# A change to a kernel

A Trainium2 kernel in Tile for eight cores. Each change is traced through the code before it is run; then its result is given, and at the end why.

## The reference

~~~python
import math
import jax, jax.numpy as jnp
from jax import lax
import numpy as np
D_MODEL = 1024
BATCH = 1
SEQ = 1024
DEPTH = 2
N_A = max(1, DEPTH // 2)
N_B = DEPTH - N_A
D_CONV = D_MODEL
CONV_K = 3
N_HEADS = 16
HEAD_DIM = D_MODEL // N_HEADS
D_ATTN = N_HEADS * HEAD_DIM
Q_BLOCK = 128
EPS = 1e-6
kernel_name = "yoco_shortconv_stickbreaking_adaln"
def rmsnorm(x, g):
    xf = x.astype(jnp.float32)
    y = xf * lax.rsqrt(jnp.mean(xf * xf, axis=-1, keepdims=True) + EPS)
    return (y * g.astype(jnp.float32)).astype(x.dtype)
def modulation(c, w, b, n):
    m = jax.nn.silu(c) @ w + b
    return jnp.split(m, n, axis=-1)
def modulated_norm(x, g, shift, scale):
    return rmsnorm(x, g) * (1.0 + scale[:, None, :]) + shift[:, None, :]
def causal_dwconv(u, w):
    return lax.conv_general_dilated(
        u, w[:, None, :].astype(u.dtype), window_strides=(1,),
        padding=[(CONV_K - 1, 0)], dimension_numbers=("NWC", "WIO", "NWC"),
        feature_group_count=u.shape[-1])
def short_conv_layer(x, c, mod_w, mod_b, norm_g, w_in, conv_w, w_out):
    shift, scale, gate = modulation(c, mod_w, mod_b, 3)
    h = modulated_norm(x, norm_g, shift, scale)
    proj = h @ w_in
    b_gate, c_gate, u, z = jnp.split(proj, 4, axis=-1)
    y = b_gate * causal_dwconv(c_gate * u, conv_w)
    y = y * jax.nn.silu(z)
    return x + gate[:, None, :] * (y @ w_out)
def stick_breaking_attention(q, k, v):
    seq = q.shape[2]
    inv_sqrt_d = 1.0 / math.sqrt(q.shape[-1])
    outs = []
    for i in range(seq // Q_BLOCK):
        q0 = i * Q_BLOCK
        kend = q0 + Q_BLOCK
        qb = q[:, :, q0:kend].astype(jnp.float32)
        kb = k[:, :, :kend].astype(jnp.float32)
        vb = v[:, :, :kend]
        z = jnp.einsum('bhqd,bhkd->bhqk', qb, kb) * inv_sqrt_d
        qpos = q0 + jnp.arange(Q_BLOCK)[:, None]
        kpos = jnp.arange(kend)[None, :]
        mask = kpos < qpos
        log_beta = jax.nn.log_sigmoid(z)
        log_1m_beta = jnp.where(mask, log_beta - z, 0.0)
        suffix = lax.cumsum(log_1m_beta, axis=3, reverse=True) - log_1m_beta
        a = jnp.where(mask, jnp.exp(log_beta + suffix), 0.0)
        outs.append(jnp.einsum('bhqk,bhkd->bhqd', a.astype(vb.dtype), vb))
    return jnp.concatenate(outs, axis=2)
def split_heads(t):
    b, s, _ = t.shape
    return t.reshape(b, s, N_HEADS, HEAD_DIM).transpose(0, 2, 1, 3)
def stick_breaking_layer(x, c, k, v, mod_w, mod_b, norm_g, w_qz, w_out):
    shift, scale, gate = modulation(c, mod_w, mod_b, 3)
    h = modulated_norm(x, norm_g, shift, scale)
    proj = h @ w_qz
    q, z = jnp.split(proj, 2, axis=-1)
    o = stick_breaking_attention(split_heads(q), k, v)
    b, _, s, _ = o.shape
    o = o.transpose(0, 2, 1, 3).reshape(b, s, D_ATTN)
    o = o * jax.nn.silu(z)
    return x + gate[:, None, :] * (o @ w_out)
def setup_float32(seed: int = 0) -> dict:
    key = jax.random.key(0)
    ks = jax.random.split(key, 20)
    D = D_MODEL
    nrm = lambda k, shape, s: jax.random.normal(k, shape, jnp.float32) * s
    return {
        "x": nrm(ks[0], (BATCH, SEQ, D), 1.0),
        "c": nrm(ks[1], (BATCH, D), 1.0),
        "a_mod_w": nrm(ks[2], (N_A, D, 3 * D), 0.02),
        "a_mod_b": nrm(ks[3], (N_A, 3 * D), 0.01),
        "a_norm_g": 1.0 + nrm(ks[4], (N_A, D), 0.02),
        "a_w_in": nrm(ks[5], (N_A, D, 4 * D_CONV), D ** -0.5),
        "a_conv_w": nrm(ks[6], (N_A, CONV_K, D_CONV), CONV_K ** -0.5),
        "a_w_out": nrm(ks[7], (N_A, D_CONV, D), D_CONV ** -0.5),
        "kv_mod_w": nrm(ks[8], (D, 2 * D), 0.02),
        "kv_mod_b": nrm(ks[9], (2 * D,), 0.01),
        "kv_norm_g": 1.0 + nrm(ks[10], (D,), 0.02),
        "w_kv": nrm(ks[11], (D, 2 * D_ATTN), D ** -0.5),
        "b_mod_w": nrm(ks[12], (N_B, D, 3 * D), 0.02),
        "b_mod_b": nrm(ks[13], (N_B, 3 * D), 0.01),
        "b_norm_g": 1.0 + nrm(ks[14], (N_B, D), 0.02),
        "b_w_qz": nrm(ks[15], (N_B, D, 2 * D_ATTN), D ** -0.5),
        "b_w_out": nrm(ks[16], (N_B, D_ATTN, D), D_ATTN ** -0.5),
        "final_norm_g": 1.0 + nrm(ks[17], (D,), 0.02),
    }
def reference_float32(x, c, a_mod_w, a_mod_b, a_norm_g, a_w_in, a_conv_w, a_w_out,
              kv_mod_w, kv_mod_b, kv_norm_g, w_kv,
              b_mod_w, b_mod_b, b_norm_g, b_w_qz, b_w_out, final_norm_g):
    k = v = None
    for layer in range(DEPTH):
        if layer < N_A:
            x = short_conv_layer(x, c, a_mod_w[layer], a_mod_b[layer], a_norm_g[layer],
                                 a_w_in[layer], a_conv_w[layer], a_w_out[layer])
        else:
            if layer == N_A:
                kv_shift, kv_scale = modulation(c, kv_mod_w, kv_mod_b, 2)
                hkv = modulated_norm(x, kv_norm_g, kv_shift, kv_scale)
                k_flat, v_flat = jnp.split(hkv @ w_kv, 2, axis=-1)
                k, v = split_heads(k_flat), split_heads(v_flat)
            j = layer - N_A
            x = stick_breaking_layer(x, c, k, v, b_mod_w[j], b_mod_b[j], b_norm_g[j],
                                     b_w_qz[j], b_w_out[j])
    return rmsnorm(x, final_norm_g)
_drawn_inputs = setup_float32
def setup_float32(seed=0):
    import zlib
    import numpy as np
    out = dict(_drawn_inputs(seed))
    spreads = {}
    factors = {'a_mod_b': 3.91,
     'a_norm_g': 3.72,
     'kv_mod_b': 8.0,
     'kv_norm_g': 8.0,
     'b_mod_b': 8.0,
     'b_norm_g': 8.0,
     'final_norm_g': 2.885}
    for name, (base, spread) in spreads.items():
        noise = np.random.default_rng([zlib.crc32(name.encode()), seed]).standard_normal(out[name].shape)
        drawn = base * np.exp(spread * noise) if base else spread * noise
        out[name] = __import__('jax').numpy.asarray(drawn.astype(out[name].dtype))
    for name, factor in factors.items():
        out[name] = (out[name] * factor).astype(out[name].dtype)
    return out
def setup_inputs():
    return {k: jnp.asarray(v).astype(jnp.bfloat16) for k, v in setup_float32(0).items()}
def reference(**inputs):
    out = reference_float32(**{k: v.astype(jnp.float32) for k, v in inputs.items()})
    return jax.tree.map(lambda v: v.astype(jnp.bfloat16), out)
~~~

## The kernel

This version passes the check below. Parts that the changes do not touch are left out, as marked.

~~~python
from concourse import mybir, bass
AF = mybir.ActivationFunctionType
OP = mybir.AluOpType
AX = mybir.AxisListType
bf = mybir.dt.bfloat16
f16 = mybir.dt.float16
f32 = mybir.dt.float32
RG = [list(range(8))]
EPS = 1e-6
def input_shard_spec():
    ax = ("core_a", "core_b", "hbm")
    return {
# ... lines 13 to 19 left out
def kernel(tc, ins, outs):
    nc = tc.nc
    ins = {k: t[tuple(slice(None) for _ in t.shape)] for k, t in ins.items()}
    PS = bass.MemoryType.PSUM
    with (
        tc.tile_pool(name="sb", bufs=1) as sb,
        tc.tile_pool(name="wk", bufs=2) as wk,
        tc.tile_pool(name="pbig", bufs=2, space=PS) as pbig,
        tc.tile_pool(name="pt", bufs=2, space=PS) as pt,
        tc.tile_pool(name="pm", bufs=1, space=PS) as pmm,
        tc.manual_schedule(),
    ):
        x = ins["x"][0]
        out = outs[0][0]
        queue = []
        def bulk(dst, src, depth=3):
            d = nc.sync.dma_start(out=dst, in_=src)
            if len(queue) >= depth:
                tc.add_manual_dep(
                    d.ins, queue[-depth].ins.name,
                    mybir.DependencyInfo(mybir.DependencyClass.Sync, mybir.DependencyReason.DATA),
                    reason="bounds the transfers in flight",
                )
            queue.append(d)
            return d
# ... lines 45 to 56 left out
        nc.scalar.dma_start(out=vecs[0:8, :], in_=rows8(ins["c"][0]))
        bmoda = sb.tile([1, 384], bf, name="bmoda")
        nc.scalar.dma_start(out=bmoda[:], in_=ins["a_mod_b"])
        nc.scalar.dma_start(out=vecs[8:16, :], in_=rows8(ins["a_norm_g"][0]))
        wam = sb.tile([128, 8, 384], bf, name="wam", tag="s6")
        amw = kxn(ins["a_mod_w"][0])
        for k0, k1 in ((0, 3), (3, 6), (6, 8)):
            bulk(wam[:, k0:k1], amw[:, k0:k1])
# ... lines 65 to 67 left out
        xtt = sb.tile([128, 4, 1024], bf, name="xtt", tag="s8x")
        xh = sb.tile([4, 1024], bf, name="xh")
        def load_x(s, j):
            bulk(xtt[:, 2 * s + j, :], x[bass.ds(hh * 256 + (512 * s + 128 * j), 128), :])
        wins = [sb.tile([128, 8, 2, 256], bf, name=f"win{i}", tag=("s8a", "s8b")[i]) for i in range(2)]
        winv = ins["a_w_in"][0].rearrange("(a p) (g c) -> p a g c", p=128, g=4)
        def load_win(i, j):
            src = (2, 1, 3, 0)[2 * i + j]
            for k0 in (0, 4):
                bulk(wins[i][:, k0:k0 + 4, j], winv[:, k0:k0 + 4, src, bass.ds(g4 * 256, 256)])
        load_x(0, 0)
        load_x(0, 1)
        load_win(0, 0)
        load_win(0, 1)
        load_x(1, 0)
        load_x(1, 1)
        nc.sync.dma_start(out=xh[0:2, :], in_=x[bass.ds(hh * 254, 2), :])
        nc.sync.dma_start(out=xh[2:4, :], in_=x[bass.ds(hh * 256 + 510, 2), :])
        cwr = sb.tile([3, 256], bf, name="cwr")
        nc.sync.dma_start(out=cwr[:], in_=ins["a_conv_w"][0][:, bass.ds(g4 * 256, 256)])
        load_win(1, 0)
        load_win(1, 1)
        wkm = sb.tile([128, 8, 640], bf, name="wkm")
        kmw = kxn(ins["kv_mod_w"])
        bmw = kxn(ins["b_mod_w"][0])
        nc.sync.dma_start(out=vecs2[0:8, :], in_=rows8(ins["kv_norm_g"]))
        nc.sync.dma_start(out=vecs2[8:16, :], in_=rows8(ins["b_norm_g"][0]))
        bmodb = sb.tile([1, 640], bf, name="bmodb")
        nc.sync.dma_start(out=bmodb[:, 0:256], in_=ins["kv_mod_b"].unsqueeze(0))
        nc.sync.dma_start(out=bmodb[:, 256:640], in_=ins["b_mod_b"])
        for k0 in (0, 4):
            bulk(wkm[:, k0:k0 + 4, 0:256], kmw[:, k0:k0 + 4])
        for k0, k1 in ((0, 3), (3, 6), (6, 8)):
            bulk(wkm[:, k0:k1, 256:640], bmw[:, k0:k1])
# ... lines 102 to 108 stand in the diff
                bulk(wao[:, k0:k0 + 4, o * 256:(o + 1) * 256], aow[:, k0:k0 + 4, o * 256:(o + 1) * 256])
        wp = sb.tile([128, 8, 4, 128], bf, name="wp")
        wqv = ins["b_w_qz"][0].rearrange("(a p) (g c) -> p a g c", p=128, g=2)
        wkv = ins["w_kv"].rearrange("(a p) (g c) -> p a g c", p=128, g=2)
        for g in (2, 0, 3, 1):
# ... lines 114 to 121 stand in the diff
                out=gfin[c * 32:(c + 1) * 32, :],
                in_=ins["final_norm_g"][c * 256:(c + 1) * 256].unsqueeze(0).broadcast_to([32, 256]),
            )
        ident = sb.tile([128, 128], bf, name="ident")
        nc.gpsimd.memset(ident[:], 0.0)
        nc.gpsimd.affine_select(
            out=ident[:], in_=ident[:], compare_op=OP.not_equal, fill=1.0, base=0,
            pattern=[[-1, 128]], channel_multiplier=1,
        )
        identh = sb.tile([128, 128], f16, name="identh")
        nc.gpsimd.tensor_copy(identh[:], ident[:])
        mneg = sb.tile([128, 128], bf, name="mneg")
        nc.gpsimd.memset(mneg[:], 0.0)
        nc.gpsimd.affine_select(
            out=mneg[:], in_=mneg[:], compare_op=OP.is_ge, fill=-1e30, base=-1,
            pattern=[[-1, 128]], channel_multiplier=1,
        )
        mhalf = sb.tile([128, 1], f32, name="mhalf")
        nc.gpsimd.memset(mhalf[:], -0.5)
        ones = sb.tile([128, 128], f32, name="ones")
        nc.gpsimd.memset(ones[:], 1.0)
        onesq = sb.tile([128, 128], bf, name="onesq")
        nc.gpsimd.memset(onesq[:], 1.0)
        onesb = sb.tile([128, 2], bf, name="onesb")
        nc.gpsimd.memset(onesb[:, 0:1], 1.0)
        nc.gpsimd.memset(onesb[:, 1:2], 0.0)
        zero1 = sb.tile([128, 1], f32, name="zero1")
        nc.gpsimd.memset(zero1[:], 0.0)
        quad = sb.tile([128, 4, 32], f32, name="quad")
        nc.gpsimd.tensor_tensor(quad[:, 0], ident[:, 0:32], ident[:, 32:64], OP.add)
        nc.gpsimd.tensor_tensor(quad[:, 1], ident[:, 64:96], ident[:, 96:128], OP.add)
        nc.gpsimd.tensor_tensor(quad[:, 0], quad[:, 0], quad[:, 1], OP.add)
        for c in range(1, 4):
            nc.gpsimd.tensor_copy(quad[:, c], quad[:, 0])
        def keep_warm(n):
            ps = pmm.tile([128, 512], f32, name="mm")
            for _ in range(n):
                nc.tensor.matmul(ps[:], ident[:], idle[:], start=True, stop=True)
# ... lines 160 to 162 left out
        def rstd_of(ssq, n, name):
            ms = wk.tile([n, 1], f32, name=f"ms{name}")
            nc.vector.tensor_scalar(ms[:], ssq, 1.0 / 1024, EPS, op0=OP.mult, op1=OP.add)
            r = wk.tile([n, 1], f32, name=f"r{name}")
            nc.gpsimd.tensor_tensor(r[:], ms[:], mhalf[0:n, :], OP.pow)
            return r
        def hilo(src, shape, name):
            hl = sb.tile([*shape, 2], bf, name=name)
            nc.vector.tensor_copy(hl[..., 0], src)
            nc.vector.tensor_tensor(hl[..., 1], src, hl[..., 0], OP.subtract)
            return hl
        def interleave(*gens):
            gens = list(gens)
            while gens:
                gens = [g for g in gens if next(g, g) is not g]
        def exchange(dst, src, **kw):
            with tc.collective(replica_groups=RG, shared_outs=[dst], sems=1, **kw) as cc:
                (recv,) = cc.sems
                inc = cc.remote_dma_broadcast_einops(dst, src, remote_sem=recv, rearrange="R p S f -> S p R f")
                cc.wait_inc(recv, inc, acquire=[dst])
        def opened(dst, **kw):
            cm = tc.collective(replica_groups=RG, shared_outs=[dst], sems=1, **kw)
            cc = cm.__enter__()
            def send(src, **pattern):
                (recv,) = cc.sems
                inc = cc.remote_dma_broadcast_einops(dst, src, remote_sem=recv, **pattern)
                cc.wait_inc(recv, inc, acquire=[dst])
                cm.__exit__(None, None, None)
            return send
        GATHER = dict(repeat="R p f -> S p R f")
        SCATTER = dict(rearrange="R p S f -> S p R f")
        def gather(dst, src, **kw):
            with tc.collective(replica_groups=RG, shared_outs=[dst], sems=1, **kw) as cc:
                (recv,) = cc.sems
                inc = cc.remote_dma_broadcast_einops(dst, src, remote_sem=recv, repeat="R p f -> S p R f")
                cc.wait_inc(recv, inc, acquire=[dst])
        vc = sb.tile([128, 38], f32, name="vc")
        fl = sb.tile([128, 1], f32, name="fl")
        nc.vector.tensor_copy(fl[:], flags[:, bass.ds(vid, 1)])
        keep_warm(5)
        pv = pt.tile([128, 64], bf, name="t")
        nc.tensor.transpose(pv[:, 0:8], vecs[0:8, :], ident[0:8, 0:8])
        sc = sb.tile([128, 8], f32, name="sc")
        nc.scalar.activation(sc[:], pv[:, 0:8], AF.Silu)
        sc2 = hilo(sc[:], [128, 8], "sc2")
        keep_warm(3)
        def modulate(w, nblk, bias, name, **kw):
            every = sb.tile([128, 8, nblk], f32, name=name + "_all")
            send = opened(every[:], **kw)
            ps = pt.tile([128, nblk, 2], f32, name="t")
            for j in range(nblk):
                for k in range(8):
                    nc.tensor.matmul(ps[:, j, :], w[:, k, j * 128:(j + 1) * 128], sc2[:, k, :], start=(k == 0), stop=False)
                nc.tensor.matmul(
                    ps[:, j, :], bias[0:1, j * 128:(j + 1) * 128], onesb[0:1, :], start=False, stop=True
                )
            m = sb.tile([128, nblk], f32, name=name)
            nc.vector.tensor_reduce(m[:], ps[:], axis=AX.X, op=OP.add)
            send(m[:], **GATHER)
            return every
        moda = modulate(wam, 3, bmoda, "moda")[:].rearrange("p r j -> p (r j)")
# ... lines 224 to 230 stand in the diff
            nc.scalar.activation(junk[:], rows, AF.Square, accum_out=ssq[:])
            r = wk.tile([n, 1], f32, name="rx")
            nc.gpsimd.tensor_scalar(r[:], ssq[:], 1024 * EPS, None, op0=OP.add)
            nc.gpsimd.tensor_tensor(r[:], r[:], mhalf[0:n, :], OP.pow)
            xn = wk.tile([n, 1024], bf, name="xn")
            nc.vector.tensor_scalar(xn[:], rows, r[:], 32.0, op0=OP.mult, op1=OP.mult)
            return xn
        def modulated(dst, src, k):
            if k < 4:
                nc.scalar.activation(dst, src, AF.Identity, scale=gsa[:, k:k + 1], bias=sha[:, k:k + 1])
            else:
                nc.vector.tensor_scalar(dst, src, gsa[:, k:k + 1], sha[:, k:k + 1], op0=OP.mult, op1=OP.add)
        def transposed_x(p, xn):
            for k in range(8):
                nc.tensor.transpose(p[:, k], xn[:, k * 128:(k + 1) * 128], ident[:])
        xoT = sb.tile([128, 8, 128], bf, name="xoT")
        cwd = sb.tile([128, 6, 128], bf, name="cwd")
        cu = sb.tile([128, 2, 2, 258], bf, name="cu")
        x1T = [sb.tile([128, 8, 64], f32, name=f"x1T{h}") for h in range(2)]
        yrs = [sb.tile([128, 8, 2, 32], bf, name=f"yr{h}") for h in range(2)]
        x1hl = []
        xall = [sb.tile([128, 8, 8, 64], bf, name=f"xall{h}") for h in range(2)]
        def proj_a(ps, i, js, s):
            for cb in range(2):
                for n, k in enumerate((4, 0, 5, 1, 6, 2, 7, 3)):
                    for j in js:
                        nc.tensor.matmul(
                            ps[:, j, cb * 256:cb * 256 + 256], wins[i][:, k, j, cb * 128:cb * 128 + 128],
                            hT[:, k, 4 + s * 256:260 + s * 256], start=(n == 0), stop=(n == 7),
                        )
        def halo():
            ph = pmm.tile([128, 2, 2, 4], f32, name="po")
            for j in range(2):
                for cb in range(2):
                    for k in range(8):
                        nc.tensor.matmul(
                            ph[:, j, cb, :], wins[0][:, k, j, cb * 128:cb * 128 + 128], hT[:, k, 0:4],
# ... lines 268 to 272 left out
            nc.vector.tensor_tensor(ch[:], ph[:, 1], uh[:], OP.mult)
            nc.vector.tensor_scalar(cu[:, 0, :, 0:2], ch[:, :, 0:2], fl[:], None, op0=OP.mult)
            nc.vector.tensor_copy(cu[:, 1, :, 0:2], ch[:, :, 2:4])
        def conv(s, sz):
            pc = pmm.tile([128, 512], f32, name=("mm", "po")[s])
# ... lines 278 to 282 left out
            csz = wk.tile([128, 512], f32, name="csz")
            nc.vector.tensor_tensor(csz[:], pc[:], sz[:], OP.mult)
            return csz
        def gated_c(s, p1):
            u = wk.tile([128, 512], f32, name="u")
            nc.scalar.copy(u[:], p1[:, 0])
            nc.vector.tensor_tensor(
                cu[:, s, :, 2:258], p1[:, 1].rearrange("p (a b) -> p a b", a=2), u[:].rearrange("p (a b) -> p a b", a=2), OP.mult
            )
        def silu_z(p2):
            sz = wk.tile([128, 512], f32, name="sz")
            nc.scalar.activation(sz[:], p2[:, 0], AF.Silu)
            return sz
        def send_y(s, p2, csz, send):
            y = wk.tile([128, 8, 2, 32], bf, name="y", tag="k1")
            nc.vector.tensor_tensor(
                y[:], p2[:, 1].rearrange("p (c S t) -> p S c t", c=2, S=8), csz[:].rearrange("p (c S t) -> p S c t", c=2, S=8), OP.mult
            )
            send(y[:].rearrange("p r c t -> p r (c t)"), **SCATTER)
        def open_y(s):
            return opened(yrs[s][:].rearrange("p r c t -> p r (c t)"), stream=f"y{s}")
        def out_a(px, s, half):
            yr = yrs[s]
            for o in range(4):
                for k in range(8):
                    nc.tensor.matmul(
                        px[:, o, :], wao[:, k, (half * 4 + o) * 128:(half * 4 + o + 1) * 128],
                        yr[:].rearrange("p (a g) c t -> p g c a t", a=2)[:, k // 2, k % 2], start=(k == 0), stop=(k == 7)
                    )
        sqs = [sb.tile([128, 8, 64], bf, name=f"sq{s}") for s in range(2)]
        def residual(px, s, half):
            o = slice(half * 4, half * 4 + 4)
            x1 = x1T[s]
            nc.vector.tensor_tensor(x1[:, o], px[:], gatea[:, o].unsqueeze(2).broadcast_to([128, 4, 64]), OP.mult)
            nc.vector.tensor_tensor(x1[:, o], x1[:, o], xoT[:, o, s * 64:(s + 1) * 64], OP.add)
            nc.scalar.activation(sqs[s][:, o], x1[:, o], AF.Square)
        def rstd_1(s):
            pss = pbig.tile([64, 1], f32, name="big")
            for k in range(8):
                nc.tensor.matmul(pss[:], sqs[s][:, k, :], onesb[:, 0:1], start=(k == 0), stop=(k == 7))
            return rstd_of(pss[:], 64, "1")
        def spread(r):
            dg = wk.tile([64, 64], f32, name="dg")
            nc.vector.tensor_scalar(dg[:], ident[0:64, 0:64], r[:], None, op0=OP.mult)
# ... lines 327 to 335 stand in the diff
        keep_warm(5)
        p0a = pt.tile([128, 4, 256], bf, name="t")
        p0b = pt.tile([128, 4, 256], bf, name="t")
        xn0 = normed(xtt[:, 0, :], 128)
        xn1 = normed(xtt[:, 1, :], 128)
        pv2 = pmm.tile([128, 64], bf, name="po")
        nc.tensor.transpose(pv2[:, 0:16], vecs[0:16, :], ident[0:16, 0:16])
        nc.vector.tensor_copy(vc[:, 8:16], pv2[:, 8:16])
        for j, xn in ((0, xn0), (1, xn1)):
            for k in (4, 0, 5, 1, 6, 2, 7, 3):
                p = p0a if k < 4 else p0b
                nc.tensor.transpose(p[:, k % 4, j * 128:j * 128 + 128], xn[:, k * 128:(k + 1) * 128], ident[:])
        keep_warm(3)
        nc.vector.scalar_tensor_tensor(gsa[:], moda[:, 8:16], 1.0, vc[:, 8:16], OP.add, OP.mult)
        for k in range(8):
            modulated(hT[:, k, 4:260], (p0a if k < 4 else p0b)[:, k % 4, :], k)
        xn2 = normed(xtt[:, 2, :], 128)
        xn3 = normed(xtt[:, 3, :], 128)
        xnh = normed(xh[:], 4)
        p1 = pbig.tile([128, 2, 512], f32, name="big")
        proj_a(p1, 0, (0, 1), 0)
        gated_c(0, p1)
        p2 = pt.tile([128, 8, 128], bf, name="t")
        transposed_x(p2, xn2)
        p3 = pt.tile([128, 8, 128], bf, name="t")
        transposed_x(p3, xn3)
        ph = pmm.tile([128, 8, 4], bf, name="po")
        for k in range(8):
            nc.tensor.transpose(ph[:, k, :], xnh[:, k * 128:(k + 1) * 128], ident[0:4, 0:4])
        hh1 = sb.tile([128, 8, 4], f32, name="hh1")
        nc.vector.tensor_tensor(hh1[:], ph[:], gsa[:].unsqueeze(2).broadcast_to([128, 8, 4]), OP.mult)
        nc.vector.tensor_tensor(hT[:, :, 0:4], hh1[:], sha.unsqueeze(2).broadcast_to([128, 8, 4]), OP.add)
        pv3 = pmm.tile([128, 64], bf, name="mm")
        for cb in range(2):
            nc.tensor.transpose(pv3[:, cb * 4:cb * 4 + 3], cwr[:, cb * 128:(cb + 1) * 128], ident[0:3, 0:3])
        nc.vector.tensor_copy(vc[:, 32:38].rearrange("p (j c) -> p c j", c=2), pv3[:, 0:8].rearrange("p (c j) -> p c j", c=2)[:, :, 0:3])
        pz = pbig.tile([128, 2, 512], f32, name="big")
        proj_a(pz, 1, (0,), 0)
        for j, p in ((0, p2), (1, p3)):
            for k in range(8):
                dst, src = hT[:, k, 260 + 128 * j:388 + 128 * j], p[:, k, :]
                if j == 0:
                    nc.scalar.activation(dst, src, AF.Identity, scale=gsa[:, k:k + 1], bias=sha[:, k:k + 1])
                else:
                    nc.vector.tensor_scalar(dst, src, gsa[:, k:k + 1], sha[:, k:k + 1], op0=OP.mult, op1=OP.add)
        for j in range(6):
            nc.vector.tensor_scalar(cwd[:, j], ident[:], vc[:, 32 + j:33 + j], None, op0=OP.mult)
# ... lines 383 to 385 left out
        proj_a(pz, 1, (1,), 0)
        csz = conv(0, sz0)
        send_y(0, pz, csz, sy)
        p1 = pbig.tile([128, 2, 512], f32, name="big")
        proj_a(p1, 0, (0, 1), 1)
        gated_c(1, p1)
        mod2 = modulate(wkm, 5, bmodb, "mod2", stream="mod2")
        mkv = sb.tile([128, 16], f32, name="mkv")
        mb = sb.tile([128, 24], f32, name="mb")
        gsk = sb.tile([128, 8], f32, name="gsk")
        gsb = sb.tile([128, 8], f32, name="gsb")
        pz = pbig.tile([128, 2, 512], f32, name="big")
        proj_a(pz, 1, (0,), 1)
        sz1 = silu_z(pz)
        po = pt.tile([128, 8, 128], bf, name="t")
        for k in range(8):
            nc.tensor.transpose(po[:, k, :], xo[:, k * 128:(k + 1) * 128], ident[:])
        nc.scalar.copy(xoT[:], po[:])
        pv4 = pt.tile([128, 64], bf, name="t")
        nc.tensor.transpose(pv4[:, 0:16], vecs2[:], ident[0:16, 0:16])
        nc.vector.tensor_copy(vc[:, 16:32], pv4[:, 0:16])
        csz = conv(1, sz1)
        sy = open_y(1)
        proj_a(pz, 1, (1,), 1)
        nc.vector.tensor_copy(mkv[:].rearrange("p (r j) -> p r j", j=2), mod2[:, :, 0:2])
        nc.vector.tensor_copy(mb[:].rearrange("p (r j) -> p r j", j=3), mod2[:, :, 2:5])
        nc.vector.scalar_tensor_tensor(gsk[:], mkv[:, 8:16], 1.0, vc[:, 16:24], OP.add, OP.mult)
        nc.vector.scalar_tensor_tensor(gsb[:], mb[:, 8:16], 1.0, vc[:, 24:32], OP.add, OP.mult)
# ... lines 414 to 562 stand in the diff
                    nc.tensor.matmul(
                        ps[c * 32:c * 32 + 32, :], gr[:, k, :], wbo[:, k, c * 256:c * 256 + 256], start=(k == 0), stop=False,
                        tile_position=(0, c * 32),
                    )
            for j in range(2):
                for q in range(2):
                    for c in range(4):
                        nc.tensor.matmul(
                            ps[c * 32:c * 32 + 32, j * 128:(j + 1) * 128], x1hl[s][:, c * 2 + j, a * 32:a * 32 + 32, q], ident[:],
                            start=False, stop=(j == 1 and q == 1), tile_position=(0, c * 32),
                        )
            junk = wk.tile([128, 256], bf, name="junk2", tag="junk")
            ssq = wk.tile([128, 1], f32, name="ssqf")
            nc.scalar.activation(junk[:], ps[:], AF.Square, accum_out=ssq[:])
            yield
            pss = pt.tile([128, 1], f32, name="t")
            nc.tensor.matmul(pss[:], quad[:].rearrange("p a b -> p (a b)"), ssq[:], start=True, stop=True)
            r = rstd_of(pss[:], 128, "f")
# ... lines 581 to 627 stand in the diff
~~~

## The check

Each version is built for the chip and then run in the instruction-level simulator with its race detector on. The run must end, and the outputs must be finite and agree with the reference within bounds. A version can fail by a data race, a semaphore race, a deadlock, NaN or inf, wrong values, a read of memory that it has not written, or a refusal by the build. The simulator fills memory that was never written with NaN and refuses most reads of bytes that still belong to an earlier tile. Tile gives a tile its slot at its first write; tiles of one tag take their slots in the order in which the code first writes them, while other ready work may be reordered; a deadlock over slots is found when the kernel is built.

## Change 1, to the kernel above

~~~diff
--- before.py
+++ after.py
@@ -102,7 +102,7 @@
         xo = sb.tile([128, 1024], bf, name="xo")
         for s in range(4):
             nc.sync.dma_start(out=xo[32 * s:32 * s + 32, :], in_=x[bass.ds(pid * 32 + 256 * s, 32), :])
-        wao = sb.tile([128, 8, 1024], bf, name="wao")
+        wao = sb.tile([128, 8, 1024], bf, name="wao", tag="s16")
         aow = kxn(ins["a_w_out"][0])
         for o in range(4):
             for k0 in (0, 4):
@@ -114,8 +114,6 @@
             v = wqv[:, :, g] if g < 2 else wkv[:, :, g - 2]
             bulk(wp[:, :, g], v[:, :, bass.ds(pid * 128, 128)])
         wbo = sb.tile([128, 8, 1024], bf, name="wbo")
-        for k in range(8):
-            bulk(wbo[:, k], ins["b_w_out"][0][k * 128:(k + 1) * 128, :])
         gfin = sb.tile([128, 256], bf, name="gfin")
         for c in range(4):
             nc.sync.dma_start(
@@ -224,7 +222,7 @@
         gsa = sb.tile([128, 8], f32, name="gsa")
         sha = moda[:, 0:8]
         gatea = moda[:, 16:24]
-        hT = sb.tile([128, 8, 516], bf, name="hT")
+        hT = sb.tile([128, 8, 516], bf, name="hT", tag="s8h")
         def normed(rows, n):
             junk = wk.tile([n, 1024], bf, name="junk")
             ssq = wk.tile([n, 1], f32, name="ssqx")
@@ -327,9 +325,10 @@
             prb = pbig.tile([128, 64], f32, name="big")
             nc.tensor.matmul(prb[:], ones[0:64, :], dg[:], start=True, stop=True)
             return prb
+        last_xn1 = [None]
         def send_x(s, prb, send):
             xn1 = wk.tile([128, 8, 64], bf, name="xn1", tag="k1")
-            nc.vector.tensor_tensor(xn1[:], x1T[s][:], prb[:].unsqueeze(1).broadcast_to([128, 8, 64]), OP.mult)
+            last_xn1[0] = nc.vector.tensor_tensor(xn1[:], x1T[s][:], prb[:].unsqueeze(1).broadcast_to([128, 8, 64]), OP.mult)
             send(xn1[:].rearrange("p k t -> p (k t)"), **GATHER)
         def open_x(s):
             return opened(xall[s][:].rearrange("p r k t -> p r (k t)"), stream=f"x{s}")
@@ -414,149 +413,175 @@
         send_y(1, pz, csz, sy)
         nc.scalar.activation(warm0[:], warm0[:], AF.Sigmoid)
         wpf = sb.tile([128, 4, 8, 128], bf, name="wpf")
-        folds = [(g, k) for g in (2, 0, 3, 1) for k in range(8)]
-        def fold_p(n):
-            for _ in range(min(n, len(folds))):
-                g, k = folds.pop(0)
-                nc.vector.tensor_scalar(wpf[:, g, k], wp[:, k, g], (gsb if g < 2 else gsk)[:, k:k + 1], None, op0=OP.mult)
+        def fold_p(eng, g, k0, k1):
+            for k in range(k0, k1):
+                scale = (gsb if g < 2 else gsk)[:, k:k + 1]
+                if eng is nc.scalar:
+                    eng.mul(wpf[:, g, k], wp[:, k, g], scale)
+                else:
+                    eng.tensor_scalar(wpf[:, g, k], wp[:, k, g], scale, None, op0=OP.mult)
         dgk = sb.tile([128, 8, 128], bf, name="dgk")
         for k in range(8):
-            nc.vector.tensor_scalar(dgk[:, k], ident[:], mb[:, 16 + k:17 + k], None, op0=OP.mult)
-        shk = hilo(mkv[:, 0:8], [128, 8], "shk")
-        shb = hilo(mb[:, 0:8], [128, 8], "shb")
+            nc.scalar.mul(dgk[:, k], ident[:], mb[:, 16 + k:17 + k])
+        grow = sb.tile([128, 1024], bf, name="grow")
         sx = open_x(0)
         px = [[pmm.tile([128, 4, 64], f32, name=n) for n in ("mm", "po")], [pt.tile([128, 4, 64], f32, name="t") for _ in range(2)]]
         out_a(px[0][0], 0, 0)
         residual(px[0][0], 0, 0)
+        fold_p(nc.gpsimd, 3, 0, 8)
+        fold_p(nc.scalar, 2, 0, 2)
         out_a(px[0][1], 0, 1)
         residual(px[0][1], 0, 1)
-        fold_p(4)
-        out_a(px[1][0], 1, 0)
-        r0 = rstd_1(0)
-        residual(px[1][0], 1, 0)
-        out_a(px[1][1], 1, 1)
-        prb0 = spread(r0)
-        residual(px[1][1], 1, 1)
-        send_x(0, prb0, sx)
-        sx = open_x(1)
-        keep_warm(2)
-        r1 = rstd_1(1)
-        fold_p(3)
-        prb1 = spread(r1)
-        fold_p(3)
-        send_x(1, prb1, sx)
         pg = pbig.tile([128, 8, 128], f32, name="big")
         for k in range(8):
             nc.tensor.matmul(pg[:, k, :], onesq[:], dgk[:, k], start=True, stop=True)
-        grow = sb.tile([128, 1024], bf, name="grow")
-        nc.scalar.copy(grow[:], pg[:].rearrange("p a b -> p (a b)"))
-        keep_warm(3)
+        r0 = rstd_1(0)
+        shk = hilo(mkv[:, 0:8], [128, 8], "shk")
+        shb = hilo(mb[:, 0:8], [128, 8], "shb")
+        nc.scalar.copy(grow[:, 0:512], pg[:, 0:4].rearrange("p a b -> p (a b)"))
+        nc.scalar.copy(grow[:, 512:1024], pg[:, 4:8].rearrange("p a b -> p (a b)"))
+        fold_p(nc.gpsimd, 1, 0, 4)
+        out_a(px[1][0], 1, 0)
+        prb0 = spread(r0)
+        send_x(0, prb0, sx)
+        sx = open_x(1)
+        residual(px[1][0], 1, 0)
+        fold_p(nc.scalar, 2, 2, 6)
+        out_a(px[1][1], 1, 1)
+        residual(px[1][1], 1, 1)
+        keep_warm(2)
+        r1 = rstd_1(1)
+        fold_p(nc.scalar, 2, 6, 8)
+        fold_p(nc.vector, 0, 0, 4)
         pb2 = pbig.tile([128, 4, 2], f32, name="big")
         b2 = sb.tile([128, 4], f32, name="b2")
         for g in (2, 0, 3, 1):
             for k in range(8):
                 nc.tensor.matmul(pb2[:, g, :], wp[:, k, g, :], (shb if g < 2 else shk)[:, k, :], start=(k == 0), stop=(k == 7))
-        fold_p(6)
+        prb1 = spread(r1)
+        send_x(1, prb1, sx)
+        for k in range(8):
+            d = nc.sync.dma_start(out=wbo[:, k], in_=ins["b_w_out"][0][k * 128:(k + 1) * 128, :])
+            tc.add_manual_dep(
+                d.ins, last_xn1[0].ins.name,
+                mybir.DependencyInfo(mybir.DependencyClass.Sync, mybir.DependencyReason.DATA),
+                reason="keeps the exchange first",
+            )
+        fold_p(nc.scalar, 0, 4, 8)
+        fold_p(nc.gpsimd, 1, 4, 8)
         nc.vector.tensor_reduce(b2[:], pb2[:], axis=AX.X, op=OP.add)
-        fold_p(16)
-        keep_warm(10)
+        keep_warm(2)
+        nfold = [0]
+        def fold(eng, n):
+            for _ in range(n):
+                if nfold[0] < 16:
+                    k, c = nfold[0] // 2, nfold[0] % 2
+                    nfold[0] += 1
+                    w = wbo[:, k, c * 512:(c + 1) * 512]
+                    eng.tensor_tensor(w, w, grow[:, c * 512:(c + 1) * 512], OP.mult)
         for s in range(2):
             x1hl.append(hilo(x1T[s][:], [128, 8, 64], f"x1hl{s}"))
-        def fold(n):
-            k, c = n // 2, n % 2
-            nc.gpsimd.tensor_tensor(
-                wbo[:, k, c * 512:(c + 1) * 512], wbo[:, k, c * 512:(c + 1) * 512], grow[:, c * 512:(c + 1) * 512], OP.mult
-            )
-        for n in range(10):
-            fold(n)
         qkv = sb.tile([128, 2, 1024], bf, name="qkv")
         qT, kT = qkv[:, 0, :], qkv[:, 1, :]
         vT = sb.tile([128, 1025], f16, name="vT")
-        nc.vector.memset(vT[:, 0:1], 0.0)
+        nc.gpsimd.memset(vT[:, 0:1], 0.0)
         dvT = sb.tile([128, 1024], f16, name="dvT")
         dv = sb.tile([128, 8, 128], f16, name="dv")
         zs = sb.tile([128, 1024], f32, name="zs")
         def project(ps, h, g):
             cols = slice(h * 512, h * 512 + 512)
             for k in range(8):
+                if k == 4:
+                    yield
                 rhs = xall[h][:, :, k, :].rearrange("p r (a t) -> p a r t", a=2)
-                nc.tensor.matmul(ps, wpf[:, g, k, :], rhs, start=(k == 0), stop=(k == 7))
+                nc.tensor.matmul(ps[:], wpf[:, g, k, :], rhs, start=(k == 0), stop=(k == 7))
             bias = b2[:, g:g + 1]
             if g == 0:
-                nc.scalar.activation(qT[:, cols], ps, AF.Identity, bias=bias)
+                nc.scalar.activation(qT[:, cols], ps[:], AF.Identity, bias=bias)
             elif g == 2:
-                nc.scalar.activation(kT[:, cols], ps, AF.Identity, bias=bias)
+                nc.scalar.activation(kT[:, cols], ps[:], AF.Identity, bias=bias)
             elif g == 3:
                 c0 = h * 512
-                nc.scalar.activation(vT[:, c0 + 1:c0 + 513], ps, AF.Identity, bias=bias)
-                nc.vector.tensor_tensor(dvT[:, cols], vT[:, c0:c0 + 512], vT[:, c0 + 1:c0 + 513], OP.subtract)
+                nc.scalar.activation(vT[:, c0 + 1:c0 + 513], ps[:], AF.Identity, bias=bias)
+                nc.gpsimd.tensor_tensor(dvT[:, cols], vT[:, c0:c0 + 512], vT[:, c0 + 1:c0 + 513], OP.subtract)
             else:
                 sgz = wk.tile([128, 512], f32, name="sgz", tag="u")
-                nc.scalar.activation(sgz[:], ps, AF.Sigmoid, bias=bias)
-                nc.vector.scalar_tensor_tensor(zs[:, cols], ps, bias, sgz[:], OP.add, OP.mult)
+                nc.scalar.activation(sgz[:], ps[:], AF.Sigmoid, bias=bias)
+                nc.vector.scalar_tensor_tensor(zs[:, cols], ps[:], bias, sgz[:], OP.add, OP.mult)
         def turn_v(h):
             c0 = h * 512
             p = pt.tile([128, 4, 128], f16, name="t")
             for j in range(4):
                 nc.tensor.transpose(p[:, j, :], dvT[:, c0 + j * 128:c0 + (j + 1) * 128], identh[:])
             nc.scalar.copy(dv[:, h * 4:h * 4 + 4, :], p[:])
-        NP = 5
         sbuf = [sb.tile([128, 2, 1024], f32, name=f"sbuf{i}", tag=("s8a", "s8b")[i]) for i in range(2)]
-        Pt = sb.tile([128, NP, 1024], f16, name="Pt", tag="s8x")
+        Pt = sb.tile([128, 3, 2, 1024], f16, name="Pt", tag="s8x")
+        aTb = sb.tile([128, 2, 2, 8, 128], f16, name="aTb", tag="s8h")
+        falls = sb.tile([128, 4, 8, 256], bf, name="falls", tag="s16")
         gTs = [sb.tile([128, 8, 32], bf, name=f"gT{h}") for h in range(4)]
-        pos = {}
-        units = [(i, e) for i in (0, 1, 2, 3, 7, 6, 5, 4) for e in range(2)]
-        def weigh(n0):
-            i, e = units[n0]
+        grs = [sb.tile([128, 8, 32], bf, name=f"gr{h}") for h in range(4)]
+        ORDER = (3, 2, 1, 7, 6, 5, 4, 0)
+        def weigh(i):
+            u = ORDER.index(i)
             n = 128 * (i + 1)
-            rows = slice(e * 64, e * 64 + 64)
-            z = pbig.tile([128, 1024], f32, name="big")
+            zt = [pbig.tile([128, 1024], f32, name="big") for _ in range(2)]
             for c0 in range(0, n, 512):
                 c1 = min(n, c0 + 512)
                 last = c1 == n
-                nc.tensor.matmul(z[:, c0:c1], qT[rows, i * 128:(i + 1) * 128], kT[rows, c0:c1], start=True, stop=not last)
+                for e in range(2):
+                    rows = slice(e * 64, e * 64 + 64)
+                    nc.tensor.matmul(zt[e][:, c0:c1], qT[rows, i * 128:(i + 1) * 128], kT[rows, c0:c1], start=True, stop=not last)
                 if last:
-                    nc.tensor.matmul(z[:, n - 128:n], ident[:], mneg[:], start=False, stop=True)
-            s = sbuf[(n0 // 2) % 2][:, n0 % 2, :]
-            nc.scalar.activation(s[:, 0:n], z[:, 0:n], AF.Sigmoid, scale=-0.125)
-            P = Pt[:, n0 % NP, :]
-            nc.vector.tensor_tensor_scan(
-                P[:, 0:n][:, ::-1], s[:, 0:n][:, ::-1], zero1[:].broadcast_to([128, n]), 1.0, OP.mult, OP.add
+                    for e in range(2):
+                        nc.tensor.matmul(zt[e][:, n - 128:n], ident[:], mneg[:], start=False, stop=True)
+            for e in range(2):
+                s = sbuf[u % 2][:, e, :]
+                P = Pt[:, u % 3, e, :]
+                nc.scalar.activation(s[:, 0:n], zt[e][:, 0:n], AF.Sigmoid, scale=-0.125)
+                nc.vector.tensor_tensor_scan(
+                    P[:, 0:n][:, ::-1], s[:, 0:n][:, ::-1], zero1[:].broadcast_to([128, n]), 1.0, OP.mult, OP.add
+                )
+                nc.gpsimd.affine_select(
+                    out=P[:, n - 128:n], in_=P[:, n - 128:n], compare_op=OP.is_ge, fill=0.0, base=-1,
+                    pattern=[[-1, 128]], channel_multiplier=1,
+                )
+        def turn(i):
+            u = ORDER.index(i)
+            for e in range(2):
+                P = Pt[:, u % 3, e, :]
+                p = pt.tile([128, 8, 128], f16, name="t")
+                for j in range(i + 1):
+                    nc.tensor.transpose(p[:, j, :], P[:, j * 128:(j + 1) * 128], identh[:])
+                nc.scalar.copy(aTb[:, u % 2, e, 0:i + 1, :], p[:, 0:i + 1, :])
+        def apply(i):
+            u = ORDER.index(i)
+            po = pmm.tile([128, 128], f32, name="po")
+            nc.tensor.matmul(po[:], identh[:], vT[:, i * 128:(i + 1) * 128], start=True, stop=False)
+            for j in range(i + 1):
+                for e in range(2):
+                    rows = slice(e * 64, e * 64 + 64)
+                    nc.tensor.matmul(po[rows, :], dv[:, j, rows], aTb[:, u % 2, e, j, :], start=False, stop=(j == i))
+            S0 = (i % 2) * 4
+            nc.vector.tensor_tensor(
+                gTs[i // 2][:, S0:S0 + 4, :], po[:].rearrange("p (S t) -> p S t", t=32),
+                zs[:, i * 128:(i + 1) * 128].rearrange("p (S t) -> p S t", t=32), OP.mult,
             )
-            nc.gpsimd.affine_select(
-                out=P[:, n - 128:n], in_=P[:, n - 128:n], compare_op=OP.is_ge, fill=0.0, base=-1,
-                pattern=[[-1, 128]], channel_multiplier=1,
-            )
-        def turn(n0):
-            i, e = units[n0]
-            P = Pt[:, n0 % NP, :]
-            p = pt.tile([128, 8, 128], f16, name="t")
-            for j in range(i + 1):
-                nc.tensor.transpose(p[:, j, :], P[:, j * 128:(j + 1) * 128], identh[:])
-            aT = wk.tile([128, 8, 128], f16, name="aT")
-            nc.scalar.copy(aT[:, 0:i + 1, :], p[:, 0:i + 1, :])
-            return aT
-        def apply(n0, aT):
-            i, e = units[n0]
-            rows = slice(e * 64, e * 64 + 64)
-            if e == 0:
-                pos[i] = pmm.tile([128, 128], f32, name="po")
-                nc.tensor.matmul(pos[i][:], identh[:], vT[:, i * 128:(i + 1) * 128], start=True, stop=False)
-            po = pos[i]
-            for j in range(i + 1):
-                nc.tensor.matmul(po[rows, :], dv[:, j, rows], aT[:, j, :], start=False, stop=(j == i))
-            if e == 1:
-                S0 = (i % 2) * 4
-                nc.vector.tensor_tensor(
-                    gTs[i // 2][:, S0:S0 + 4, :], po[:].rearrange("p (S t) -> p S t", t=32),
-                    zs[:, i * 128:(i + 1) * 128].rearrange("p (S t) -> p S t", t=32), OP.mult,
-                )
-        grs = [sb.tile([128, 8, 32], bf, name=f"gr{h}") for h in range(4)]
+        sequence = [("g", 1), ("g", 3), ("f", 1), ("g", 2), ("f", 3), ("g", 0), ("f", 2), ("f", 0)]
+        current = []
+        def open_next():
+            if sequence:
+                kind, n = sequence.pop(0)
+                dst = grs[n][:] if kind == "g" else falls[:, n]
+                current[:] = [(kind, n), opened(dst, stream=f"o{kind}{n}")]
+        def send_piece(kind, n, src, **pattern):
+            assert current[0] == (kind, n)
+            current[1](src, **pattern)
+            open_next()
+        open_next()
         def finish(n):
             s, a = n // 2, n % 2
             gr = grs[n]
-            fall = wk.tile([128, 8, 256], bf, name="fall")
-            send = opened(fall[:], stream="f3") if n == 2 else None
+            fall = falls[:, n]
             ps = pmm.tile([128, 256], f32, name="mm")
             for k in range(8):
                 for c in range(4):
@@ -581,47 +606,45 @@
             yield
             fin = wk.tile([128, 256], bf, name="fin")
             nc.vector.scalar_tensor_tensor(fin[:], ps[:], r[:], gfin[:], OP.mult, OP.mult)
-            if send is None:
-                send = opened(fall[:])
-            send(fin[:], **GATHER)
+            send_piece("f", n, fin[:], **GATHER)
             ov = out.rearrange("(n r t) f -> n t r f", n=4, r=8)
             for c in range(4):
-                (nc.scalar if n == 2 and c % 2 else nc.sync).dma_start(
+                (nc.scalar if n == 0 and c % 2 else nc.sync).dma_start(
                     out=ov[n, :, :, c * 256:(c + 1) * 256], in_=fall[c * 32:c * 32 + 32],
                 )
-        order = (2, 0, 3, 1)
-        aTs = {}
-        done = {}
-        nfold = [10]
-        def step(op, n):
+        parts = {}
+        def step(op, arg):
             if op == "P":
-                i = order.index(n)
-                ps = (pmm, pt)[i // 2].tile([128, 512], f32, name=("mm", "po", "t", "t")[i])
-                project(ps[:], 0, n)
-            elif op == "Q":
-                ps = pmm.tile([128, 512], f32, name="mm")
-                project(ps[:], 1, n)
-            elif op == "V":
+                h, g = int(arg[0]), int(arg[1])
+                if arg not in parts:
+                    pool, name = {"02": (pmm, "mm"), "00": (pmm, "po"), "12": (pt, "t"), "10": (pt, "t"), "03": (pmm, "mm"), "13": (pmm, "po")}.get(arg, (pmm, "mm"))
+                    ps = pool.tile([128, 512], f32, name=name)
+                    parts[arg] = project(ps, h, g)
+                next(parts[arg], None)
+                return
+            n = int(arg)
+            if op == "V":
                 turn_v(n)
             elif op == "W":
                 weigh(n)
-                if n >= 2 and nfold[0] < 16:
-                    fold(nfold[0])
-                    nfold[0] += 1
             elif op == "T":
-                aTs[n] = turn(n)
+                turn(n)
             elif op == "A":
-                apply(n, aTs.pop(n))
+                apply(n)
             elif op == "X":
-                exchange(grs[n][:], gTs[n][:], stream=f"g{n % 2}")
+                send_piece("g", n, gTs[n][:], **SCATTER)
             elif op == "F":
-                if n not in done:
-                    done[n] = finish(n)
-                next(done[n], None)
+                if n not in parts:
+                    parts[n] = finish(n)
+                next(parts[n], None)
             elif op == "K":
                 keep_warm(n)
-        plan = """P2 P0 P3 W0 W1 P1 W2 W3 V0 T0 T1 A0 W4 T2 A1 W5 Q2 T3 A2 W6 T4 A3 X0 W7 Q0 T5 A4 T6 A5 W8 Q3 T7 A6 W9 A7 X1
-            V1 W10 Q1 T8 W11 T9 A8 F0 T10 A9 W12 F0 T11 A10 W13 F0 T12 A11 X3 F1 W14 T13 A12 F1 W15 T14 A13 F1 F3 T15 A14
-            F3 A15 X2 F3 K5 F2 F2 F2"""
+            elif op == "G":
+                fold(nc.gpsimd, n)
+            elif op == "D":
+                fold(nc.vector, n)
+        plan = """P02 P02 P00 P00 D4 P12 W3 P12 P10 W2 P10 T3 W1 W7 G1 P03 P03 G2 T2 W6 P01 P01 G2 V0 A3 T1 G2 P13 P13
+            A2 X1 W5 G2 P11 P11 V1 A1 T7 G2 A7 W4 T6 A6 X3 F1 W0 T5 F1 A5 F1 F3 T4 F3 A4 X2 T0 F3 A0 X0 F2 F2 F2 K3
+            F0 F0 F0"""
         for st in plan.split():
-            step(st[0], int(st[1:]))
+            step(st[0], st[1:])
~~~

### Trace

1. Hunks in order.
   - `wao` gets tag `s16`.
   - The bulk loads of `wbo` leave the head of the kernel.
   - `hT` gets tag `s8h`.
   - `send_x` records its vector instruction in `last_xn1`.
   - Middle hunk: `fold_p` takes an engine and a range. `dgk` moves to the scalar engine. `pg`, `grow`, `shk` and `pb2` are reordered. The `wbo` DMAs return on `nc.sync` with a manual dependency. The ten upfront folds become `fold(eng, n)`. `project` becomes a generator. `Pt` becomes three slots of two heads, `aTb` takes `s8h`, `falls` takes `s16`. `weigh`, `turn` and `apply` work per block. Collectives follow `sequence`.
   - Last hunk: `finish`, `step` and a new `plan`.

2. Shared slots. `wao` is 8·1024·2 = 16384 B and `falls` is 4·8·256·2 = 16384 B. `hT` is 8·516·2 = 8256 B and `aTb` is 2·2·8·128·2 = 8192 B. `wao` is last read by `out_a(px[1][1], 1, 1)`. `falls` is first written through the opening of `f1`, which follows `X3`. `hT` is last read by the s=1 projections, before `turn(3)`. Each later tile therefore follows every accessor of the earlier one, and Tile makes the release wait on them. `Pt` grows from 10240 to 12288 B while the two `aT` buffers (4 KiB) and two `fall` buffers (8 KiB) disappear, so space falls.

3. PSUM slots before the plan. The `big` order is `pg`, pss0, prb0, pss1, `pb2`, prb1, with two slots. Both `grow` copies stand before `spread(r0)`, and so does the read of pss0 by `rstd_of`. `pb2` takes the slot of prb0, read by `send_x(0)`. prb1 takes that of pss1, already read. Then `weigh(3)` takes two: `pb2` is read by `tensor_reduce` earlier in the code, and prb1 by `send_x(1)`. No last reader stands after the next owner's first write.

4. PSUM slots in the plan. `P12` opens a `t` tile and stops at k=4, then `W3` uses only `big`, then `P12` ends. `P10` does the same around `W2`. `T3` then takes both `t` slots after both readers. `mm` goes P02, P03, P01, P11, F1, F3, F2, K3, F0, and each is closed before the next; F3's first part comes after F1's third. `po` goes P00, A3, P13, A2, A1, A7 and so on, without nesting. Could the interleaving deadlock? No owner is left open across a successor.

5. `Pt` slots, `u % 3` with ORDER 3,2,1,7,6,5,4,0. Block 7 (u=3) reuses slot 0 of block 3, and `T3` precedes `W7`. Block 6 reuses slot 1 of block 2, and `T2` precedes `W6`. Block 5 reuses slot 2, and `T1` precedes `W5`. Block 4 follows `T7`, and block 0 (u=7, slot 1) follows `T6`. `aTb` with `u % 2`: A3 before T1, A2 before T7, A1 before T6, A7 before T5, A6 before T4, A5 before T0. All close.

6. Operand readiness. W3, W2 and W1 need q and k of half 0 (P02, P00). W7 needs half 1, and the second P12 and P10 precede it. V0 follows P03. A3 follows P01 and V0. A7 follows P13, P11 and V1. Column 512 of `vT`, read by the h=1 subtraction, is written by P03. X1 follows A3 and A2; X3 follows A7 and A6; X2 follows A5 and A4; X0 follows A1 and A0.

7. Collective order. `sequence` is g1, g3, f1, g2, f3, g0, f2, f0. The plan sends X1, X3, third F1, X2, third F3, X0, third F2, third F0. The assertion holds each time, and a single collective is open at once.

8. New operands. GpSimd gets `dvT`, `vT`'s memset and `fold_p`, all in SBUF; the Trainium skill's PSUM page bars GpSimd only from PSUM. In `weigh` the two heads use different row groups, yet write different `zt` tiles and so different banks, which satisfies that page's rule on row tiles. In `apply` the two heads write disjoint partition halves of one bank after a full-width `start=True`, so each later matmul adds to a written element.

9. `fold_p` coverage. g=3: gpsimd 0–8. g=2: scalar 0–2, 2–6, 6–8. g=1: gpsimd 0–4 and 4–8. g=0: vector 0–4 and scalar 4–8. That is 32 of 32, each before its `project`.

10. `wbo` loading. The eight DMAs depend on the second `xn1` multiply, which precedes them in the code and needs none of them. `fold` reads `wbo` afterwards, a tracked read after write.

11. Gate folds. `fold` performs one of 16 pieces: `k, c = nfold[0] // 2, nfold[0] % 2`, multiplying `wbo[:, k, c * 512:(c + 1) * 512]` by `grow`. The old code ran 10 and then one per `W` up to 16. Is the new total 16? The upfront loop is gone, and `step` folds only on "G" and "D". The plan has D4 after P00 (indices 0–3), G1 after W7 (4), G2 after P03 (5–6), G2 after P01 (7–8), G2 after T1 (9–10), G2 after W5 (11–12) and G2 after T7 (13–14). The total is 4 + 1 + 5·2 = 15. Nothing after that last G2 is a G or D: A7 W4 T6 A6 X3 F1 W0 T5 F1 A5 F1 F3 T4 F3 A4 X2 T0 F3 A0 X0 F2 F2 F2 K3 F0 F0 F0.

12. Consequence. Index 15 is k=7, c=1, so `wbo[:, 7, 512:1024]` never receives `grow`. `finish` uses it at k=7 for c=2 and c=3 as `wbo[:, k, c * 256:c * 256 + 256]`. The gate is applied nowhere else to this product, since the residual comes from `x1hl` through `ident`. Output columns 512–1023 therefore take one eighth of their contraction with gate 1.

13. Size. The gate is silu(c) times 0.02-scaled weights over 1024 terms plus a bias near 0.08, so about 0.4 in spread with either sign. Replacing it by 1 changes that eighth by more than its own size. `b_norm_g` and `kv_norm_g` are near 8 after scaling, so the attention branch is not small beside the residual. The final norm then carries the wrong sum of squares to every column of the row. The values stay finite, since `wbo` there was loaded.

14. Weighing. Slots, collectives and readiness closed on printed lines. The missing sixteenth fold happens on every schedule and shows only at the comparison. Forecast: the run ends with finite, wrong outputs.

Verdict before the run: it gives wrong values (chance of passing: 4 in 100).

### Result

The version gave wrong values.

~~~text
AssertionError: relative error 1.840313e-01 > 2e-2
assert 0.18403126073697204 < 0.02
~~~

## Trying a fix

Steps 11 and 12 found this fault: the plan's D4, G1 and five G2 make 15 of 16 folds, so `wbo[:, 7, 512:1024]` stays ungated, and the message reports relative error 1.840313e-01 against the limit 2e-2. The repair supplies the sixteenth fold by turning G1 into G2.

~~~diff
--- before.py
+++ after.py
@@ -644,5 +644,5 @@
             elif op == "D":
                 fold(nc.vector, n)
-        plan = """P02 P02 P00 P00 D4 P12 W3 P12 P10 W2 P10 T3 W1 W7 G1 P03 P03 G2 T2 W6 P01 P01 G2 V0 A3 T1 G2 P13 P13
+        plan = """P02 P02 P00 P00 D4 P12 W3 P12 P10 W2 P10 T3 W1 W7 G2 P03 P03 G2 T2 W6 P01 P01 G2 V0 A3 T1 G2 P13 P13
             A2 X1 W5 G2 P11 P11 V1 A1 T7 G2 A7 W4 T6 A6 X3 F1 W0 T5 F1 A5 F1 F3 T4 F3 A4 X2 T0 F3 A0 X0 F2 F2 F2 K3
             F0 F0 F0"""
~~~

The total becomes 4 + 6·2 = 16, so index 15 is reached in the G2 after T7, before the first F1 reads `wbo`. Each piece is multiplied once, and no tile or slot is added. The run already ended without a race or deadlock, and one more SBUF multiply on GpSimd adds no unordered access. The remaining risk is a second numerical fault behind the large error; the coverage of the projections and blocks closes on the printed lines. Chance of passing: 94 in 100.

The patched version passed the check.

The run confirms the count: with the sixteenth fold the outputs agree with the reference; the patched version was not run on a chip. The patch cures the fault and gives up nothing of the change, though the G2 after T7 must now reach index 15 itself. A larger count at a later G entry before the first F1 would also supply the missing fold. No run tested the change's other hunks alone.

## Why change 1 failed

The rule comes from the reference: `x + gate[:, None, :] * (o @ w_out)` multiplies the whole product by the gate, so each of the sixteen pieces of `wbo` needs one multiplication by `grow` before `finish` reads it. Before the change, ten folds stood ahead of the plan and the `W` entries with `n >= 2` supplied six more. No unordered access is involved, so a chip executing the failing version's instructions would compute the same wrong product.

The trace in hindsight. The forecast of wrong values was right, by the real cause. Steps 11 and 12 decided it, and the patched version differs from the failing one in one plan entry alone.

Step 3 holds: in the `big` order over two slots each earlier tile's last reader stands before the next owner's first write. Step 11's "one per `W`" leaves out the old guard `n >= 2`, which skipped W0 and W1; the old total of 16 stands.

Step 13's size was an estimate that the message did not test closely; it gives only one error for the whole output. The passing run settles the doubts on slots, collectives and the `po` halves of steps 2 to 8 for the simulator only.

To carry over. When a fixed loop of weight updates is spread over entries of a schedule string, add up the entries that stand before the first read and compare the total with the number of blocks that later code reads.
